# A change to a kernel

A Trainium2 kernel in Tile. Each change is traced through the code before it is run; then its result is given, and at the end why.

## The inputs

From the reference program:

~~~python
D_MODEL = 1024
BATCH = 1
SEQ = 1024
DEPTH = 1
D_HEAD = 64
A_WIDTH = D_MODEL // 4
B_HEADS = (D_MODEL // 2) // D_HEAD
B_WIDTH = B_HEADS * D_HEAD
C_WIDTH = D_MODEL // 4
D_MIX = A_WIDTH + B_WIDTH + C_WIDTH
SPLIT_SIZES = (A_WIDTH, A_WIDTH, A_WIDTH,
               B_WIDTH, B_WIDTH, B_WIDTH,
               C_WIDTH, C_WIDTH)
IN_COLS = sum(SPLIT_SIZES)
DILATED_BRANCHES = ((128, 1), (512, 4), (2048, 16))
BLK = 128
NUM_BUCKETS = 32
MAX_DISTANCE = 2048
SHORT_CONV = 3
CONFORMER_CONV = 31
FFN_CONV = 3
D_FF = ((8 * D_MODEL // 3 + 127) // 128) * 128
EPS = 1e-6
NEG = -1e30
kernel_name = 'hybrid_shortconv_dilatedattn_conformer_trunk'
_drawn_inputs = setup_inputs
def setup_inputs(seed: int = 0) -> dict:
    key = jax.random.key(seed)
    ks = jax.random.split(key, 20)
    f32 = jnp.float32
    def nrm(k, shape, scale):
        return jax.random.normal(k, shape, f32) * scale
    return {
        'x': nrm(ks[0], (BATCH, SEQ, D_MODEL), 1.0),
        'norm_mix_g': 1.0 + nrm(ks[1], (DEPTH, D_MODEL), 0.02),
        'w_in': nrm(ks[2], (DEPTH, D_MODEL, IN_COLS), D_MODEL ** -0.5),
        'conv_a_w': nrm(ks[3], (DEPTH, SHORT_CONV, A_WIDTH), SHORT_CONV ** -0.5),
        'conv_c_w': nrm(ks[4], (DEPTH, CONFORMER_CONV, C_WIDTH), CONFORMER_CONV ** -0.5),
        'conv_c_b': nrm(ks[5], (DEPTH, C_WIDTH), 0.02),
        'ln_c_g': 1.0 + nrm(ks[6], (DEPTH, C_WIDTH), 0.02),
        'ln_c_b': nrm(ks[7], (DEPTH, C_WIDTH), 0.02),
        'out_norm_g': 1.0 + nrm(ks[8], (DEPTH, D_MIX), 0.02),
        'w_out': nrm(ks[9], (DEPTH, D_MIX, D_MODEL), D_MIX ** -0.5),
        'norm_ffn_g': 1.0 + nrm(ks[10], (DEPTH, D_MODEL), 0.02),
        'w_up': nrm(ks[11], (DEPTH, D_MODEL, 2 * D_FF), D_MODEL ** -0.5),
        'conv_f_w': nrm(ks[12], (DEPTH, FFN_CONV, 2 * D_FF), FFN_CONV ** -0.5),
        'w_down': nrm(ks[13], (DEPTH, D_FF, D_MODEL), D_FF ** -0.5),
        'rel_bias': nrm(ks[14], (NUM_BUCKETS, B_HEADS), 0.5),
        'final_g': 1.0 + nrm(ks[15], (D_MODEL,), 0.02),
    }
def setup_inputs(seed=0):
    import zlib
    import numpy as np
    out = dict(_drawn_inputs(seed))
    spreads = {}
    factors = {'conv_c_b': 3.675,
     'ln_c_g': 5.919,
     'ln_c_b': 7.292,
     'out_norm_g': 3.947,
     'norm_ffn_g': 5.157,
     'final_g': 2.867}
    for name, (base, spread) in spreads.items():
        noise = np.random.default_rng([zlib.crc32(name.encode()), seed]).standard_normal(out[name].shape)
        drawn = base * np.exp(spread * noise) if base else spread * noise
        out[name] = __import__('jax').numpy.asarray(drawn.astype(out[name].dtype))
    for name, factor in factors.items():
        out[name] = (out[name] * factor).astype(out[name].dtype)
    return out
~~~

## The kernel

This version passes the check below. Parts that the changes do not touch are left out, as marked.

~~~python
from contextlib import ExitStack
import math
import numpy as np
import concourse.bass as bass
import concourse.tile as tile
from concourse import mybir
F32 = mybir.dt.float32
F32R = mybir.dt.float32r
AF = mybir.ActivationFunctionType
ALU = mybir.AluOpType
P = 128
S = 1024
D = 1024
KT = D // P
TT = S // P
NH = 8
DFF = 2816
FT = DFF // P
EPS = 1e-6
NB = 32
MAXD = 2048
L = 1152
OFF = {}
# ... lines 24 to 28 left out
NPAR = _o
def body(tc, x_t, par, cst, rel, oneh, nlnc, wc, w_cols, wv, w_out, w_up, w_down, out):
    nc = tc.nc
    es = ExitStack()
    V, A, G, T = nc.vector, nc.scalar, nc.gpsimd, nc.tensor
    def pool(name, side=None, space=None, bufs=1):
        kw = dict(name=name, bufs=bufs)
        if space is not None:
            kw["space"] = space
        if side is not None:
            kw["side"] = side
        if space != bass.MemoryType.DRAM:
            kw["reuse_waits"] = "tile"
        cm = tc.tile_pool(**kw)
        return cm, cm.__enter__()
    def close(*cms):
        for cm in cms:
            cm.__exit__(None, None, None)
    PS = bass.MemoryType.PSUM
# ... lines 48 to 50 left out
    c_const, const = pool("const", "left")
    c_w, wp = pool("w", "right")
    def f(ap):
        return ap.bitcast(F32)
    def split(src, hi, lo, lo_eng, g=None):
        if g is None:
            A.copy(hi, src)
            lo_eng.tensor_tensor(out=lo, in0=src, in1=f(hi), op=ALU.subtract)
        else:
            A.activation(out=hi, in_=src, func=AF.Copy, scale=g)
            V.scalar_tensor_tensor(out=lo, in0=src, scalar=g, in1=f(hi),
                                        op0=ALU.mult, op1=ALU.subtract)
    def load_w(src, pl=None, lo_eng=None):
        pl = pl or wp
        raw = wp.tile([P, 1024], F32, name="w_raw", tag="w_raw", bufs=2)
        nc.sync.dma_start(out=raw, in_=src)
        nb = 2 if pl is wp else 3
        hi = pl.tile([P, 1024], F32R, name="w_hi", tag="w_hi", bufs=nb)
        lo = pl.tile([P, 1024], F32R, name="w_lo", tag="w_lo", bufs=nb)
        split(raw, hi, lo, lo_eng or G)
        return hi, lo
    def mm3(ps, whi, wlo, xhi, xlo, start, stop):
        T.matmul(ps, whi, xhi, start=start, stop=False)
        T.matmul(ps, whi, xlo, start=False, stop=False)
        T.matmul(ps, wlo, xhi, start=False, stop=stop)
    pr = const.tile([P, NPAR], F32, name="pr")
    nc.scalar.dma_start(out=pr, in_=par)
    ident = const.tile([P, P], F32, name="ident")
    nc.scalar.dma_start(out=ident, in_=cst)
    ones = const.tile([P, 1], F32, name="ones")
    V.memset(ones, 1.0)
    def col(name, i):
        return pr[:, OFF[name] + i:OFF[name] + i + 1]
    def stat_cols(psum, sq_tiles, scale, eps, nt, pl, tag="mm"):
        st = psum.tile([P, 8], F32, name="st_ps", tag=tag)
        for t in range(nt):
            for i, q in enumerate(sq_tiles):
                T.matmul(st[:, t:t + 1], q[:, t * P:(t + 1) * P], ones,
                         start=(i == 0), stop=(i == len(sq_tiles) - 1))
        c = pl.tile([P, 8], F32, name="st_c", tag="st_c", bufs=4)
        if eps is None:
            V.tensor_scalar(out=c[:, :nt], in0=st[:, :nt], scalar1=scale, scalar2=None, op0=ALU.mult)
        else:
            V.tensor_scalar(out=c[:, :nt], in0=st[:, :nt], scalar1=scale, scalar2=eps,
                            op0=ALU.mult, op1=ALU.add)
            A.activation(out=c[:, :nt], in_=c[:, :nt], func=AF.Sqrt)
            V.reciprocal(out=c[:, :nt], in_=c[:, :nt])
        return c
    n_scr = [0]
    def bcast_rows(psum, c, nrow, pl, tag="mm"):
        tp = psum.tile([P, P], F32, name="tr_ps", tag=tag)
        T.transpose(out=tp[:nrow, :], in_=c[:, :nrow], identity=ident)
        r = pl.tile([16, P], F32, name="tr_r", tag="tr_r", bufs=2)
        V.tensor_copy(r[:nrow], tp[:nrow, :])
        n_scr[0] += 1
        d = dr.tile([nrow, P], F32, name=f"scr{n_scr[0]}")
        nc.sync.dma_start(out=d, in_=r[:nrow])
        return d
    def bcast(psum, c, dst, tag="mm"):
        d = bcast_rows(psum, c, 8, const, tag)
        nc.sync.dma_start(out=dst, in_=d.rearrange("(o a) b -> o (a b)", o=1).broadcast_to([P, S]))
    c_mm, mm = pool("mm", space=PS, bufs=4)
    def mmt(name):
        return mm.tile([P, 1024], F32, name=name, tag="mm")
    c_y, yp = pool("y", "right")
    yb = [yp.tile([P, S], F32, name=f"yb{i}") for i in range(4)]
    c_x, xp = pool("xg", "right")
    xh = [xp.tile([P, S], F32R, name=f"xh{k}") for k in range(KT)]
    xl = [xp.tile([P, S], F32R, name=f"xl{k}") for k in range(KT)]
    r1b = xp.tile([P, S], F32, name="r1b")
    c_a0, a0 = pool("a0", "left")
    c_ev, ev = pool("ev", "left")
    yc = [ev.tile([P, S], F32, name=f"yc{i}") for i in range(2)]
    def evt(name):
        return ev.tile([P, 1054], F32, name=name, tag="ev", bufs=6)
    acc = evt("acc")
    grp = [mmt(f"c{i}") for i in range(3)]
    grp_mm = []
    def group(k, hi, lo):
        for i in range(3):
            b = (k % 2) * 384 + i * P
            for h in range(2):
                hs = slice(h * 512, (h + 1) * 512)
                mm3(grp[i][:, hs], hi[:, b:b + P], lo[:, b:b + P], xh[k][:, hs], xl[k][:, hs],
                    k == 0, k == KT - 1)
    for k in range(KT):
        if k % 2 == 0:
            raw = wp.tile([P, 1024], F32, name="w_raw", tag="w_raw", bufs=2)
            nc.sync.dma_start(out=raw[:, :768].rearrange("p (b c) -> p b c", b=2),
                              in_=wc[k:k + 2].rearrange("b p c -> p b c"))
            hi = wp.tile([P, 1024], F32R, name="w_hi", tag="w_hi", bufs=2)
            lo = wp.tile([P, 1024], F32R, name="w_lo", tag="w_lo", bufs=2)
            split(raw[:, :768], hi[:, :768], lo[:, :768], G)
        xr = yb[k] if k < 4 else (yc[k - 4] if k < 6 else a0.tile([P, S], F32, name="g", tag="g", bufs=2))
        nc.sync.dma_start(out=xr, in_=x_t[k * P:(k + 1) * P, :])
        split(xr, xh[k], xl[k], V, col("g1", k))
        sq = acc if k == 0 else evt("sq")
        A.activation(out=sq[:, :S], in_=xr, func=AF.Square)
# ... lines 149 to 155 left out
        if k == 7:
            r1c = stat_cols(mm, [acc], 1.0 / D, EPS, 8, const)
            r1col = const.tile([P, 8], F32, name="r1col")
            V.tensor_copy(r1col, r1c)
            bcast(mm, r1col, r1b)
            for q in grp_mm:
                group(*q)
    def proj(i, name):
        hi, lo = load_w(w_cols[i])
        ps = mmt(name)
        for k in range(KT):
            for h in range(2):
                hs = slice(h * 512, (h + 1) * 512)
                ks = slice(k * P, (k + 1) * P)
                mm3(ps[:, hs], hi[:, ks], lo[:, ks], xh[k][:, hs], xl[k][:, hs], k == 0, k == KT - 1)
        return ps
    u = [evt("u0"), None]
    PADC = 30
    def c_val(i, ps):
        G.memset(u[i][:, :PADC], 0.0)
        V.tensor_tensor(out=u[i][:, PADC:PADC + S], in0=ps, in1=r1b, op=ALU.mult)
    def c_gate(i, ps):
        t = evt("gt")
        V.tensor_tensor(out=t[:, :S], in0=ps, in1=r1b, op=ALU.mult)
        A.activation(out=t[:, :S], in_=t[:, :S], func=AF.Sigmoid)
        V.tensor_tensor(out=u[i][:, PADC:PADC + S], in0=u[i][:, PADC:PADC + S], in1=t[:, :S], op=ALU.mult)
    def c_conv(i, taps):
        for j in taps:
            if j == 30:
                A.activation(out=yc[i], in_=u[i][:, PADC:PADC + S], func=AF.Identity,
                             scale=col("cwc", 30 * 2 + i), bias=col("cbc", i))
            else:
                V.scalar_tensor_tensor(out=yc[i], in0=u[i][:, j:j + S], scalar=col("cwc", j * 2 + i), in1=yc[i],
                                       op0=ALU.mult, op1=ALU.add)
# ... lines 190 to 195 left out
    vd = dr.tile([TT, P, NH * P], F32, name="vd")
    vps = [mmt(f"v{i}") for i in range(4)]
    for k in range(KT):
        if k % 2 == 0:
            raw = wp.tile([P, 1024], F32, name="w_raw", tag="w_raw", bufs=2)
            nc.sync.dma_start(out=raw.rearrange("p (b c) -> p b c", b=2),
                              in_=wv[k:k + 2].rearrange("b p c -> p b c"))
            hi = wp.tile([P, 1024], F32R, name="w_hi", tag="w_hi", bufs=2)
            lo = wp.tile([P, 1024], F32R, name="w_lo", tag="w_lo", bufs=2)
# ... lines 205 to 211 left out
    NFREE = 30
    for i, j in conv[:NFREE]:
        c_conv(i, (j,))
    for t0 in range(0, TT, 2):
        vts = []
        for t in (t0, t0 + 1):
            pv = vps[t0 // 2][:, (t % 2) * 512:(t % 2) * 512 + 512].rearrange("p (h c) -> p h c", c=64)
            vt = ev.tile([P, 8, 2, 64], F32R, name="vt", tag="fr", bufs=6)
# ... lines 220 to 225 left out
    def conv_rest(n):
        with tc.issue_after(vlast.ins):
            for i, j in conv[cpos[0]:cpos[0] + n]:
                c_conv(i, (j,))
        cpos[0] += n
    cpos = [NFREE]
    fs = dr.tile([NH, P, L], F32, name="fs")
    rel_t = evt("rel_t")[:, :P]
    V.memset(rel_t, 0.0)
    nc.scalar.dma_start(out=rel_t[:NB, :NH], in_=rel)
    def bias_strips():
        for lo_, w in ((0, 512), (512, 512), (1024, 128)):
            fps = mmt("fps")
            oq = evt("oq")
            nc.scalar.dma_start(out=oq[:, :w], in_=oneh[:, lo_:lo_ + w])
            nc.scalar.dma_start(out=oq[:NH, 512:512 + w], in_=nlnc[:, lo_:lo_ + w])
            T.matmul(fps[:, :w], rel_t, oq[:, :w], start=True, stop=True)
            V.scalar_tensor_tensor(out=oq[:NH, 512:512 + w], in0=fps[:NH, :w], scalar=-1.0,
                                   in1=oq[:NH, 512:512 + w], op0=ALU.mult, op1=ALU.add)
            nc.scalar.dma_start(out=fs[:, :, lo_:lo_ + w],
                                in_=oq[:NH, 512:512 + w].rearrange("h (o l) -> h o l", o=1).broadcast_to([NH, P, w]))
    def sumsq(tiles, pl_tile):
        a = pl_tile("ss_a")
        for i, t in enumerate(tiles):
            if i == 0:
                A.activation(out=a[:, :S], in_=t, func=AF.Square)
            else:
                s = pl_tile("ss_s")
                A.activation(out=s[:, :S], in_=t, func=AF.Square)
                V.tensor_tensor(out=a[:, :S], in0=a[:, :S], in1=s[:, :S], op=ALU.add)
        return a
    qk = [dr.tile([2, P, S], F32, name=f"qk{i}") for i in range(8)]
    def proj_qk(i, pos, tmp=None):
        ps = proj(pos, "qk")
        t = tmp[0] if tmp else evt("qt")
        if i < 4:
            V.scalar_tensor_tensor(out=t[:, :S], in0=ps, scalar=-0.125, in1=r1b, op0=ALU.mult, op1=ALU.mult)
        else:
            V.tensor_tensor(out=t[:, :S], in0=ps, in1=r1b, op=ALU.mult)
        if tmp:
            hi, lo = tmp[1:]
        else:
            hi = ev.tile([P, S], F32R, name="q_hi", tag="fr", bufs=6)
            lo = ev.tile([P, S], F32R, name="q_lo", tag="fr", bufs=6)
        split(t[:, :S], hi, lo, V)
        nc.sync.dma_start(out=qk[i][0], in_=f(hi))
        nc.sync.dma_start(out=qk[i][1], in_=f(lo))
    yd = [dr.tile([P, S], F32, name=f"yd{i}") for i in range(4)]
    def a_gate(i):
        t = evt("ah")
        V.tensor_tensor(out=t[:, :S], in0=proj(1 + 3 * i, "ah"), in1=r1b, op=ALU.mult)
        G.tensor_tensor(out=t[:, :S], in0=t[:, :S], in1=r1b, op=ALU.mult)
        return t
    def a_conv(i, t):
        pd = evt("pd")
        G.memset(pd[:, :2], 0.0)
        V.tensor_tensor(out=pd[:, 2:2 + S], in0=proj(2 + 3 * i, "ac"), in1=t[:, :S], op=ALU.mult)
        A.activation(out=t[:, :S], in_=pd[:, 2:2 + S], func=AF.Copy, scale=col("cwa", 2 * 2 + i))
        for j in (1, 0):
            V.scalar_tensor_tensor(out=t[:, :S], in0=pd[:, j:j + S], scalar=col("cwa", j * 2 + i),
                                   in1=t[:, :S], op0=ALU.mult, op1=ALU.add)
        G.tensor_tensor(out=t[:, :S], in0=t[:, :S], in1=r1b, op=ALU.mult)
    def a_out(i, t):
        V.tensor_tensor(out=yb[i], in0=proj(3 + 3 * i, "ab"), in1=t[:, :S], op=ALU.mult)
    def group_norm(ys, ids, a):
        c = stat_cols(mm, [a], 1.0 / 256, EPS, 8, const)
        rb = evt("gn_r")
        bcast(mm, c, rb[:, :S])
        for y_, i in zip(ys, ids):
            V.scalar_tensor_tensor(out=y_, in0=y_, scalar=col("gout", i), in1=rb[:, :S],
                                   op0=ALU.mult, op1=ALU.mult)
            nc.sync.dma_start(out=yd[i % 4], in_=y_)
# ... lines 298 to 300 left out
    a_conv(0, t0)
# ... lines 302 to 304 left out
    lna = evt("ln_a")
    V.tensor_tensor(out=lna[:, :S], in0=yc[0], in1=yc[1], op=ALU.add)
    t1 = a_gate(1)
    a_conv(1, t1)
    a_out(1, t1)
    c = stat_cols(mm, [lna], 1.0 / 256, None, 8, const)
    lnm = evt("ln_m")
    bcast(mm, c, lnm[:, :S])
    aa = sumsq(yb[:2], evt)
    proj_qk(0, 7)
    group_norm(yb[:2], (0, 1), aa)
    for i in (0, 1):
        V.tensor_tensor(out=yc[i], in0=yc[i], in1=lnm[:, :S], op=ALU.subtract)
    a = sumsq(yc, evt)
    proj_qk(4, 8)
    bias_strips()
    c = stat_cols(mm, [a], 1.0 / 256, EPS, 8, const)
    lnr = evt("ln_r")
    bcast(mm, c, lnr[:, :S])
    for i in (0, 1):
        V.scalar_tensor_tensor(out=yc[i], in0=yc[i], scalar=col("lng", i), in1=lnr[:, :S],
                               op0=ALU.mult, op1=ALU.mult)
        A.activation(out=yc[i], in_=yc[i], func=AF.Silu, bias=col("lnb", i))
    ac = sumsq(yc, evt)
    proj_qk(1, 9)
    proj_qk(5, 10, (yb[2], yb[3].bitcast(F32R), yb[2].bitcast(F32R)))
    group_norm(yc, (6, 7), ac)
    close(c_ev, c_mm)
    c_a1, a1 = pool("a1", "left")
    c_ps, psS = pool("psS", space=PS, bufs=1)
    c_ps2, psL = pool("psL", space=PS, bufs=1)
    c_pt, psT = pool("psT", space=PS, bufs=2)
    c_pv, psV = pool("psV", space=PS, bufs=2)
    c_pf, psF = pool("psF", space=PS, bufs=1)
    def load_head(h):
        j, s = h // 2, (h % 2) * 64
        sa = a0.tile([P, S], F32R, name="sa", tag="sa", bufs=2)
        sb = a0.tile([P, S], F32R, name="sb", tag="sb", bufs=2)
        sm = a0.tile([P, S], F32R, name="sm", tag="sm", bufs=2)
        g = a0.tile([P, S], F32, name="g", tag="g", bufs=2)
        vv = a0.tile([P, TT, P], F32R, name="vv", tag="vv", bufs=2)
        for dst, src in ((sa, qk[j][0:1]), (sb, qk[j][1:2])):
            G.dma_start(out=dst, in_=src[:, s:s + 64, :].broadcast_to([2, 64, S]))
        G.dma_start(out=sm, in_=qk[4 + j][:, s:s + 64, :])
        fv = fs[h].rearrange("p l -> (p l)")[127:127 + P * (L - 1)].rearrange("(p l) -> p l", p=P)
        nc.sync.dma_start(out=g, in_=fv[:, :S])
        G.dma_start(out=vv, in_=vd[:, :, h * P:(h + 1) * P].rearrange("t p c -> p t c"))
        return sa, sb, sm, g, vv
    NPT = 3
    pth = [a1.tile([P, 4 * P], F32R, name=f"pth{i}") for i in range(NPT)]
    ptl = [a1.tile([P, 4 * P], F32R, name=f"ptl{i}") for i in range(NPT)]
    NPZ = 2
    pzh = [a1.tile([P, 4 * P], F32R, name=f"pzh{i}") for i in range(NPZ)]
    pzl = [a1.tile([P, 4 * P], F32R, name=f"pzl{i}") for i in range(NPZ)]
# ... lines 359 to 361 left out
    den = [a1.tile([P, 16], F32, name=f"den{j}") for j in range(4)]
    mn = a1.tile([P, 64], F32, name="mn")
    SEG = {0: [256], 1: [256], 2: [384], 3: [512], 4: [512, 256], 5: [512, 256], 6: [512, 384], 7: [512, 512]}
    heads = {0: load_head(0), 1: load_head(1)}
    def score(h, qi):
        sa, sb, sm, g, _ = heads[h]
        n = (qi + 1) * P
        if qi < 4:
            ps = psS.tile([P, 512], F32, name="s_ps", tag="s_ps")
        else:
            ps = psL.tile([P, 1024], F32, name="l_ps", tag="l_ps")
        o = 0
        for w in SEG[qi]:
            T.matmul(ps[:, o:o + w], sa[:, qi * P:(qi + 1) * P], sm[:, o:o + w], start=True, stop=False)
            T.matmul(ps[:, o:o + w], sb[:, qi * P:(qi + 1) * P], sm[:, o:o + w], start=False, stop=True)
            o += w
        p = a1.tile([P, (qi // 2 + 1) * 256], F32, name=f"p{qi // 2}", tag=f"p{qi // 2}", bufs=2)
        ix = h * 8 + qi
        m0 = 896 - P * qi
        V.tensor_tensor_reduce(out=p[:, :n], in0=ps[:, :n], in1=g[:, m0:m0 + n], op0=ALU.add, op1=ALU.min,
                               scale=1.0, scalar=3e38, accum_out=mn[:, ix:ix + 1])
        dc = (h % 2) * 8 + qi
        A.activation(out=p[:, :n], in_=p[:, :n], func=AF.Exp, scale=-1.0, bias=mn[:, ix:ix + 1],
                     accum_out=den[h // 2][:, dc:dc + 1])
        return p
    pvt = {}
    def t_chunk(h, pi, k0):
        p0, p1 = prob.get((h, 2 * pi)), prob.get((h, 2 * pi + 1))
        last = k0 == 2 * pi
        bl = [(p0, k0), (p1, k0)] + ([] if last else [(p0, k0 + 1)]) + [(p1, k0 + 1)]
        tp = psT.tile([P, 512], F32, name="t_ps", tag="t_ps")
        for i, (p, kj) in enumerate(bl):
            T.transpose(out=tp[:, i * P:(i + 1) * P], in_=p[:, kj * P:(kj + 1) * P], identity=ident)
        n = len(bl) * P
        if last:
            i = cnt["pz"] % NPZ
            cnt["pz"] += 1
            th, tl, o = pzh[i], pzl[i], P
        else:
            i = cnt["pt"] % NPT
            cnt["pt"] += 1
            th, tl, o = pth[i], ptl[i], 0
        A.copy(th[:, o:o + n], tp[:, :n])
        V.tensor_tensor(out=tl[:, o:o + n], in0=tp[:, :n], in1=f(th[:, o:o + n]), op=ALU.subtract)
        return h, pi, k0, th, tl
    def pv_chunk(h, pi, k0, th, tl):
        nk = 2 * pi + 2
        last = k0 == 2 * pi
        if pi % 2 == 0 and k0 == 0:
            pvt[h] = psV.tile([P, 512], F32, name="pv_ps", tag="pv_ps")
        ov = pvt[h][:, (pi % 2) * 256:(pi % 2) * 256 + 256]
        vv = heads[h][4]
        for kj in (k0, k0 + 1):
            w = vv[:, kj, :]
            for ii, t in enumerate((th, tl)):
                if not last:
                    r = t[:, (kj - k0) * 256:(kj - k0) * 256 + 256]
                elif kj == k0:
                    r = t[:, P:3 * P]
                else:
                    z = t[:, :P]
                    r = bass.AP(tensor=z.tensor, offset=z.offset, ap=[z.ap[0], [3 * P, 2], [1, P]])
                T.matmul(ov, w, r, start=(kj == 0 and ii == 0), stop=(kj == nk - 1 and ii == 1))
        if pi % 2 == 1 and last:
            pv = pvt[h]
            s, o = (0, 64) if h % 2 == 0 else (64, 0)
            tmp = a1.tile([P, 512], F32, name="pv_t", tag="pv_t", bufs=2)
            A.copy(tmp[s:s + 64, :], pv[o:o + 64, :])
            hs = slice((pi // 2) * 512, (pi // 2) * 512 + 512)
            V.tensor_tensor(out=yb[h // 2][s:s + 64, hs], in0=pv[s:s + 64, :], in1=tmp[s:s + 64, :], op=ALU.add)
            if pi == 3 and h % 2 == 1:
                finish_pair(h // 2)
    def pair_den(j):
        V.reciprocal(out=den[j], in_=den[j])
        d = bcast_rows(psT, den[j], 16, const, tag="t_ps")
        rb = a1.tile([P, S], F32, name="rden", tag="rden", bufs=1)
        for z in range(2):
            nc.sync.dma_start(out=rb[z * 64:(z + 1) * 64, :],
                              in_=d[z * 8:(z + 1) * 8].rearrange("(o a) b -> o (a b)", o=1).broadcast_to([64, S]))
        return rb
    def finish_pair(j):
        V.tensor_tensor(out=yb[j], in0=yb[j], in1=rden.pop(j), op=ALU.mult)
    rden = {}
    def more_qk():
        for i, pos in ((2, 11), (6, 12), (3, 13), (7, 14)):
            whi, wlo = load_w(w_cols[pos])
            for h in range(2):
                hs = slice(h * 512, (h + 1) * 512)
                ps = psF.tile([P, 512], F32, name="f_ps", tag="f_ps")
                for k in range(KT):
                    ks = slice(k * P, (k + 1) * P)
                    mm3(ps, whi[:, ks], wlo[:, ks], xh[k][:, hs], xl[k][:, hs], k == 0, k == KT - 1)
                    yield 1
                t = a1.tile([P, 512], F32, name="f_t", tag="f_t", bufs=1)
                if i < 4:
                    V.scalar_tensor_tensor(out=t, in0=ps, scalar=-0.125, in1=r1b[:, hs], op0=ALU.mult, op1=ALU.mult)
                else:
                    V.tensor_tensor(out=t, in0=ps, in1=r1b[:, hs], op=ALU.mult)
                hi = a1.tile([P, 512], F32R, name="f_hi", tag="f_hi", bufs=1)
                lo = a1.tile([P, 512], F32R, name="f_lo", tag="f_lo", bufs=1)
                split(t, hi, lo, G)
                nc.sync.dma_start(out=qk[i][0][:, hs], in_=f(hi))
                nc.sync.dma_start(out=qk[i][1][:, hs], in_=f(lo))
    fill = more_qk()
    fill_done = []
    yh, yl = [None] * 8, [None] * 8
    later = {}
    def post_a():
        later["yhl"], yp2 = pool("yhl", "right")
        for i in range(8):
            yh[i] = yp2.tile([P, S], F32R, name=f"yh{i}")
            yl[i] = yp2.tile([P, S], F32R, name=f"yl{i}")
        for i in (6, 7, 0, 1):
            t = wp.tile([P, 1024], F32, name="w_raw", tag="w_raw", bufs=2)
            nc.sync.dma_start(out=t, in_=yd[i % 4])
            yield
            split(t, yh[i], yl[i], V)
            yield
    def filler(n):
        for _ in range(n):
            if next(fill, 0) == 0:
                fill_done.append(1)
                return
    prob = {}
    chunks = [(h, pi, k0) for h in range(NH) for pi in range(4) for k0 in range(0, 2 * pi + 2, 2)]
    AHEAD, LAG = 3, 2
    due = {}
    for i, (h, pi, k0) in enumerate(chunks):
# ... lines 490 to 492 left out
    def emit_scores(i):
        for h, qi in due.get(i, ()):
            prob[h, qi] = score(h, qi)
    emit_scores(-1)
    pend = []
    post = None
    NF = 64
    done = 0
    for i, ch in enumerate(chunks):
        emit_scores(i)
        want = min(NF, (i + 1) * 3 // 2)
        filler((want - done + 1) // 2)
        pend.append(t_chunk(*ch))
        if ch[1:] == (3, 6) and ch[0] % 2 == 1:
            rden[ch[0] // 2] = pair_den(ch[0] // 2)
        filler((want - done) - (want - done + 1) // 2)
        done = want
        if i == 45:
            filler(1)
            close(c_x)
            post = post_a()
        if len(pend) > LAG:
            pv_chunk(*pend.pop(0))
        if i % 10 == 3 and 10 < i < 70:
            heads[i // 10 + 1] = load_head(i // 10 + 1)
        if post is not None and i % 2:
            next(post, None)
    for q in pend:
        pv_chunk(*q)
        next(post, None)
    for _ in post:
        pass
    close(c_pf, c_pv, c_pt, c_ps2, c_ps)
    c_mm, mm = pool("mm3", space=PS, bufs=4)
    close(c_a1, c_a0)
    c_h, hp = pool("h2", "left")
    hh_ = [hp.tile([P, S], F32R, name=f"hh{k}") for k in range(KT)]
    hl_ = [hp.tile([P, S], F32R, name=f"hl{k}") for k in range(KT)]
    r2b = hp.tile([P, S], F32, name="r2b")
    c_e3, e3 = pool("e3", "left")
    rbb = e3.tile([P, S], F32, name="rbb")
    acc2 = e3.tile([P, S], F32, name="acc2")
    def out_mm(ps, w, ks):
        for k in ks:
            for h in range(2):
                hs = slice(h * 512, (h + 1) * 512)
                kk = slice(k * P, (k + 1) * P)
                mm3(ps[:, hs], w[0][:, kk], w[1][:, kk], yh[k][:, hs], yl[k][:, hs],
                    k == ks[0], k == ks[-1])
    AC, BB = (6, 7, 0, 1), (2, 3, 4, 5)
    wo = {d: load_w(w_out[d]) for d in (0, 1)}
    pac, pbb = {}, {}
    for d in (0, 1):
        pac[d] = mmt("oac")
        out_mm(pac[d], wo[d], AC)
    for j in range(4):
        split(yb[j], yh[2 + j], yl[2 + j], V, col("gout", 2 + j))
    ssb = None
    for j in range(4):
        s_ = e3.tile([P, S], F32, name="sq2", tag="sq2", bufs=2)
        A.activation(out=s_, in_=yb[j], func=AF.Square)
        if ssb is None:
            ssb = s_
        else:
            V.tensor_tensor(out=ssb, in0=ssb, in1=s_, op=ALU.add)
    x2d = [dr.tile([P, S], F32, name=f"x2d{d}") for d in range(8)]
    for d in range(8):
        if d > 1:
            wo[d] = load_w(w_out[d])
            pac[d] = mmt("oac")
            out_mm(pac[d], wo[d], AC)
        pbb[d] = mmt("obb")
        out_mm(pbb[d], wo[d], BB)
        if d == 0:
            st = stat_cols(mm, [ssb], 1.0 / 512, EPS, 8, const)
            bcast(mm, st, rbb)
        xr = e3.tile([P, S], F32, name="xr2", tag="xr2", bufs=2)
        nc.sync.dma_start(out=xr, in_=x_t[d * P:(d + 1) * P, :])
        xb = e3.tile([P, S], F32, name="xb2", tag="xb2", bufs=1)
        V.tensor_tensor(out=xb, in0=pbb[d], in1=rbb, op=ALU.mult)
        V.tensor_tensor(out=xr, in0=pac[d], in1=xr, op=ALU.add)
        V.tensor_tensor(out=xr, in0=xr, in1=xb, op=ALU.add)
        nc.sync.dma_start(out=x2d[d], in_=xr)
        split(xr, hh_[d], hl_[d], V, col("g2", d))
        if d == 0:
            A.activation(out=acc2, in_=xr, func=AF.Square)
        else:
            sq = e3.tile([P, S], F32, name="sq2", tag="sq2", bufs=2)
            A.activation(out=sq, in_=xr, func=AF.Square)
            V.tensor_tensor(out=acc2, in0=acc2, in1=sq, op=ALU.add)
    close(c_e3, later["yhl"], c_y)
    c_act, ap_ = pool("act", "right")
    act = [ap_.tile([P, S], F32, name=f"act{j}") for j in range(FT)]
    c_ea, eap = pool("ea", "right")
    c_u, up = pool("u", "left")
    NU = 2
    ut = [up.tile([P, S + 2], F32, name=f"ut{i}") for i in range(NU)]
# ... lines 590 to 592 left out
    def up_mm(ps, w, k):
        for h in range(2):
            hs = slice(h * 512, (h + 1) * 512)
            kk = slice(k * P, (k + 1) * P)
            mm3(ps[:, hs], w[0][:, kk], w[1][:, kk], hh_[k][:, hs], hl_[k][:, hs], k == 0, k == KT - 1)
    def up_post(ps, m):
        t = ut[iu[0] % NU]
        iu[0] += 1
        V.tensor_tensor(out=t[:, 2:], in0=ps, in1=r2b, op=ALU.mult)
        c = up.tile([P, S], F32, name="cv", tag="cv", bufs=2)
        A.activation(out=c, in_=t[:, 2:], func=AF.Copy, scale=col("cwf", 2 * 44 + m))
        for j in (1, 0):
            V.scalar_tensor_tensor(out=c, in0=t[:, j:j + S], scalar=col("cwf", j * 44 + m), in1=c,
                                   op0=ALU.mult, op1=ALU.add)
        return c
    for j in range(FT):
        wg, wl_ = load_w(w_up[2 * j]), load_w(w_up[2 * j + 1])
        pg, pl_ = mmt("pg"), mmt("pl")
        if j == 0:
            for k in range(KT):
                up_mm(pg, wg, k)
                up_mm(pl_, wl_, k)
            c = stat_cols(mm, [acc2], 1.0 / D, EPS, 8, const)
            bcast(mm, c, r2b)
        else:
            for k in range(KT):
                up_mm(pg, wg, k)
            for k in range(KT):
                up_mm(pl_, wl_, k)
        cg = up_post(pg, j)
        A.activation(out=cg, in_=cg, func=AF.Silu)
        cv = up_post(pl_, FT + j)
        V.tensor_tensor(out=act[j], in0=cg, in1=cv, op=ALU.mult)
    close(c_u, c_h, c_mm)
    c_dn, dn = pool("dn", "left")
    c_dp, dps = pool("dps", space=PS)
    LAG = 3
    NBUF = LAG + 1
    def wd_tiles(kt, h):
        hs = slice(h * 512, (h + 1) * 512)
        raw = wp.tile([P, D], F32, name="w_raw", tag="w_raw", bufs=2)
        nc.sync.dma_start(out=raw, in_=w_down[kt * P:(kt + 1) * P, :])
        early = h == 0 and kt < 2
        pl, tg, nb = (wp, "w", 2) if early else (dn, "wd", NBUF)
        wh = pl.tile([P, D], F32R, name=f"{tg}_hi", tag=f"{tg}_hi", bufs=nb)
        wl = pl.tile([P, D], F32R, name=f"{tg}_lo", tag=f"{tg}_lo", bufs=nb)
        split(raw, wh, wl, V if kt % 4 == 3 or early else G)
        pl, nb = (eap, 1) if h == 0 and kt == 0 else (dn, NBUF)
        ah = pl.tile([P, 512], F32R, name="a_hi", tag="a_hi", bufs=nb)
        al = pl.tile([P, 512], F32R, name="a_lo", tag="a_lo", bufs=nb)
        split(act[kt][:, hs], ah, al, V)
        return wh, wl, ah, al
    def finalize(h, x3, acc3):
        hs = slice(h * 512, (h + 1) * 512)
        st = dps.tile([P, 512], F32, name="st3", tag="d_ps7")
        for t in range(4):
            T.matmul(st[:, t:t + 1], acc3[:, t * P:(t + 1) * P], ones, start=True, stop=True)
        c = const.tile([P, 8], F32, name="st_c", tag="st_c", bufs=4)
        V.tensor_scalar(out=c[:, :4], in0=st[:, :4], scalar1=1.0 / D, scalar2=EPS, op0=ALU.mult, op1=ALU.add)
        A.activation(out=c[:, :4], in_=c[:, :4], func=AF.Sqrt)
        V.reciprocal(out=c[:, :4], in_=c[:, :4])
        rp = dps.tile([P, 512], F32, name="rp3", tag="d_ps7")
        for t in range(4):
            T.matmul(rp[:, t * P:(t + 1) * P], c[:, t:t + 1].broadcast_to([P, P]), ident, start=True, stop=True)
        r3 = dn.tile([P, 512], F32, name="r3", tag="r3", bufs=1)
# ... lines 658 to 662 left out
    for h in range(2):
        hs = slice(h * 512, (h + 1) * 512)
        ps = {}
        tiles = {}
        def dmm(d, kt):
            if d not in ps:
                ps[d] = dps.tile([P, 512], F32, name=f"d_ps{d}", tag=f"d_ps{d}")
            wh, wl, ah, al = tiles[kt]
            ds = slice(d * P, (d + 1) * P)
            mm3(ps[d], wh[:, ds], wl[:, ds], ah, al, kt == 0, kt == FT - 1)
# ... lines 673 to 686 left out
        acc3 = dn.tile([P, 512], F32, name="acc3", tag="acc3", bufs=2)
        for d in range(8):
            for kt in range(FT - LAG, FT):
                dmm(d, kt)
            t = dn.tile([P, 512], F32, name=f"x3_{d}", tag=f"x3_{d}")
# ... lines 692 to 695 left out
            else:
                sq = dn.tile([P, 512], F32, name="sq3", tag="sq3", bufs=2)
# ... lines 698 to 705 left out
def _consts():
    d = 1023 - np.arange(L)
    dd = np.maximum(d, 0)
    me = NB // 2
    big = me + (np.log(np.maximum(dd, 1) / me) / math.log(MAXD / me) * (NB - me)).astype(np.int64)
    bucket = np.where(dd < me, dd, np.minimum(big, NB - 1))
    oneh = np.zeros((P, L), np.float32)
    oneh[bucket, np.arange(L)] = 1.0
    c = ((d <= 128).astype(int) + ((d % 4 == 0) & (d <= 512)) + (d % 16 == 0)) * (d >= 0)
    nl = np.where(c > 0, -np.log(np.maximum(c, 1)), 1e30).astype(np.float32)
    return oneh, np.ascontiguousarray(np.broadcast_to(nl, (NH, L)))
def _layout(x, norm_mix_g, w_in, conv_a_w, conv_c_w, conv_c_b, ln_c_g, ln_c_b, out_norm_g, w_out,
            norm_ffn_g, w_up, conv_f_w, w_down, rel_bias, final_g):
    asc = np.ascontiguousarray
    def cols(v):
        v = np.asarray(v)
        n = v.shape[-1] // P
        return v.reshape(-1, n, P).transpose(2, 0, 1).reshape(P, -1)
    par = np.concatenate([cols(a) for a in (norm_mix_g[0], out_norm_g[0], norm_ffn_g[0], final_g, conv_a_w[0],
                                            conv_c_w[0], conv_c_b[0], ln_c_g[0], ln_c_b[0], conv_f_w[0])], axis=1)
    def tiles(w):
        n = w.shape[1] // P
        return w.reshape(KT, P, n, P).transpose(2, 1, 0, 3).reshape(n, P, KT * P)
    wi = np.asarray(w_in[0])
    t = tiles(wi)
    first = np.concatenate([wi[:, 2304:2432], wi[:, 2560:2688], wi[:, 2432:2560]], axis=1).reshape(KT, P, 384)
    order = [21] + [0, 4, 2, 1, 5, 3] + [6, 10, 7, 11, 8, 12, 9, 13]
    wu = tiles(np.asarray(w_up[0]))
    wu = wu.reshape(2, FT, P, 1024).transpose(1, 0, 2, 3).reshape(2 * FT, P, 1024)
    oneh, nlnc = _consts()
    return [asc(np.asarray(x)[0].T), asc(par), np.eye(P, dtype=np.float32), asc(rel_bias), oneh, nlnc,
            asc(first), asc(t[order]), asc(wi[:, 1792:2304].reshape(KT, P, 512)),
            asc(tiles(np.asarray(w_out[0]))), asc(wu), asc(w_down[0])]
def kernel(**inputs):
    import concourse.bacc as bacc
    from concourse.bass_utils import run_bass_kernel_spmd
    arrs = _layout(**{k: np.asarray(v) for k, v in inputs.items()})
    nc = bacc.Bacc("TRN2", target_bir_lowering=False, num_devices=1)
    arrays, aps = {}, []
    for i, a in enumerate(arrs):
        arrays[f"in{i}"] = a
        aps.append(nc.dram_tensor(f"in{i}", a.shape, mybir.dt.from_np(a.dtype), kind="ExternalInput").ap())
    aps.append(nc.dram_tensor("out_0_dram", (D, S), F32, kind="ExternalOutput").ap())
    with tile.TileContext(nc, schedule_with_timeline_sim=True) as tc:
        body(tc, *aps)
    r = run_bass_kernel_spmd(nc, [arrays], core_ids=[0])
    return np.ascontiguousarray(r.results[0]["out_0_dram"].T)[None]
~~~

## The check

Each version is built for the chip and then run in the instruction-level simulator with its race detector on. The run must end, and the outputs must be finite and agree with the reference within bounds. A version can fail by a data race, a semaphore race, a deadlock, NaN or inf, wrong values, a read of memory that it has not written, or a refusal by the build. The simulator fills memory that was never written with NaN and refuses most reads of bytes that still belong to an earlier tile. Tile gives a tile its slot at its first write; tiles of one tag take their slots in the order in which the code first writes them, while other ready work may be reordered; a deadlock over slots is found when the kernel is built.

## Change 1, to the kernel above

~~~diff
--- before.py
+++ after.py
@@ -81,13 +81,13 @@
     V.memset(ones, 1.0)
     def col(name, i):
         return pr[:, OFF[name] + i:OFF[name] + i + 1]
-    def stat_cols(psum, sq_tiles, scale, eps, nt, pl, tag="mm"):
+    def stat_mm(psum, sq, nt, tag="mm"):
         st = psum.tile([P, 8], F32, name="st_ps", tag=tag)
         for t in range(nt):
-            for i, q in enumerate(sq_tiles):
-                T.matmul(st[:, t:t + 1], q[:, t * P:(t + 1) * P], ones,
-                         start=(i == 0), stop=(i == len(sq_tiles) - 1))
-        c = pl.tile([P, 8], F32, name="st_c", tag="st_c", bufs=4)
+            T.matmul(st[:, t:t + 1], sq[:, t * P:(t + 1) * P], ones, start=True, stop=True)
+        return st
+    def stat_fin(st, scale, eps, nt):
+        c = const.tile([P, 8], F32, name="st_c", tag="st_c", bufs=4)
         if eps is None:
             V.tensor_scalar(out=c[:, :nt], in0=st[:, :nt], scalar1=scale, scalar2=None, op0=ALU.mult)
         else:
@@ -106,9 +106,10 @@
         d = dr.tile([nrow, P], F32, name=f"scr{n_scr[0]}")
         nc.sync.dma_start(out=d, in_=r[:nrow])
         return d
+    def row_to(d, dst):
+        nc.sync.dma_start(out=dst, in_=d.rearrange("(o a) b -> o (a b)", o=1).broadcast_to([P, S]))
     def bcast(psum, c, dst, tag="mm"):
-        d = bcast_rows(psum, c, 8, const, tag)
-        nc.sync.dma_start(out=dst, in_=d.rearrange("(o a) b -> o (a b)", o=1).broadcast_to([P, S]))
+        row_to(bcast_rows(psum, c, 8, const, tag), dst)
     c_mm, mm = pool("mm", space=PS, bufs=4)
     def mmt(name):
         return mm.tile([P, 1024], F32, name=name, tag="mm")
@@ -154,12 +155,13 @@
                 group(*q)
             grp_mm = []
         if k == 7:
-            r1c = stat_cols(mm, [acc], 1.0 / D, EPS, 8, const)
+            r1c = stat_fin(stat_mm(mm, acc, 8), 1.0 / D, EPS, 8)
             r1col = const.tile([P, 8], F32, name="r1col")
             V.tensor_copy(r1col, r1c)
             bcast(mm, r1col, r1b)
             for q in grp_mm:
                 group(*q)
+    hooks = {}
     def proj(i, name):
         hi, lo = load_w(w_cols[i])
         ps = mmt(name)
@@ -168,7 +170,17 @@
                 hs = slice(h * 512, (h + 1) * 512)
                 ks = slice(k * P, (k + 1) * P)
                 mm3(ps[:, hs], hi[:, ks], lo[:, ks], xh[k][:, hs], xl[k][:, hs], k == 0, k == KT - 1)
+            for fn in hooks.pop(k, ()):
+                fn()
         return ps
+    def hook(k, fn):
+        hooks.setdefault(k, []).append(fn)
+    def stat_hook(sq, scale, eps, k0, k1, then):
+        box = {}
+        def first():
+            box["c"] = stat_fin(stat_mm(mm, sq, 8), scale, eps, 8)
+        hook(k0, first)
+        hook(k1, lambda: then(bcast_rows(mm, box["c"], 8, const)))
     u = [evt("u0"), None]
     PADC = 30
     def c_val(i, ps):
@@ -233,17 +245,16 @@
     rel_t = evt("rel_t")[:, :P]
     V.memset(rel_t, 0.0)
     nc.scalar.dma_start(out=rel_t[:NB, :NH], in_=rel)
-    def bias_strips():
-        for lo_, w in ((0, 512), (512, 512), (1024, 128)):
-            fps = mmt("fps")
-            oq = evt("oq")
-            nc.scalar.dma_start(out=oq[:, :w], in_=oneh[:, lo_:lo_ + w])
-            nc.scalar.dma_start(out=oq[:NH, 512:512 + w], in_=nlnc[:, lo_:lo_ + w])
-            T.matmul(fps[:, :w], rel_t, oq[:, :w], start=True, stop=True)
-            V.scalar_tensor_tensor(out=oq[:NH, 512:512 + w], in0=fps[:NH, :w], scalar=-1.0,
-                                   in1=oq[:NH, 512:512 + w], op0=ALU.mult, op1=ALU.add)
-            nc.scalar.dma_start(out=fs[:, :, lo_:lo_ + w],
-                                in_=oq[:NH, 512:512 + w].rearrange("h (o l) -> h o l", o=1).broadcast_to([NH, P, w]))
+    def bias_strip(lo_, w):
+        fps = mmt("fps")
+        oq = evt("oq")
+        nc.scalar.dma_start(out=oq[:, :w], in_=oneh[:, lo_:lo_ + w])
+        nc.scalar.dma_start(out=oq[:NH, 512:512 + w], in_=nlnc[:, lo_:lo_ + w])
+        T.matmul(fps[:, :w], rel_t, oq[:, :w], start=True, stop=True)
+        V.scalar_tensor_tensor(out=oq[:NH, 512:512 + w], in0=fps[:NH, :w], scalar=-1.0,
+                               in1=oq[:NH, 512:512 + w], op0=ALU.mult, op1=ALU.add)
+        nc.scalar.dma_start(out=fs[:, :, lo_:lo_ + w],
+                            in_=oq[:NH, 512:512 + w].rearrange("h (o l) -> h o l", o=1).broadcast_to([NH, P, w]))
     def sumsq(tiles, pl_tile):
         a = pl_tile("ss_a")
         for i, t in enumerate(tiles):
@@ -287,17 +298,11 @@
         G.tensor_tensor(out=t[:, :S], in0=t[:, :S], in1=r1b, op=ALU.mult)
     def a_out(i, t):
         V.tensor_tensor(out=yb[i], in0=proj(3 + 3 * i, "ab"), in1=t[:, :S], op=ALU.mult)
-    def group_norm(ys, ids, a):
-        c = stat_cols(mm, [a], 1.0 / 256, EPS, 8, const)
-        rb = evt("gn_r")
-        bcast(mm, c, rb[:, :S])
-        for y_, i in zip(ys, ids):
-            V.scalar_tensor_tensor(out=y_, in0=y_, scalar=col("gout", i), in1=rb[:, :S],
-                                   op0=ALU.mult, op1=ALU.mult)
-            nc.sync.dma_start(out=yd[i % 4], in_=y_)
     conv_rest(7)
     t0 = a_gate(0)
     conv_rest(6)
+    for k, (lo_, w) in ((1, (0, 512)), (3, (512, 512)), (5, (1024, 128))):
+        hook(k, lambda lo_=lo_, w=w: bias_strip(lo_, w))
     a_conv(0, t0)
     conv_rest(6)
     a_out(0, t0)
@@ -306,29 +311,35 @@
     V.tensor_tensor(out=lna[:, :S], in0=yc[0], in1=yc[1], op=ALU.add)
     t1 = a_gate(1)
     a_conv(1, t1)
+    lnm = evt("ln_m")
+    stat_hook(lna, 1.0 / 256, None, 0, 2, lambda d: row_to(d, lnm[:, :S]))
     a_out(1, t1)
-    c = stat_cols(mm, [lna], 1.0 / 256, None, 8, const)
-    lnm = evt("ln_m")
-    bcast(mm, c, lnm[:, :S])
     aa = sumsq(yb[:2], evt)
-    proj_qk(0, 7)
-    group_norm(yb[:2], (0, 1), aa)
     for i in (0, 1):
         V.tensor_tensor(out=yc[i], in0=yc[i], in1=lnm[:, :S], op=ALU.subtract)
     a = sumsq(yc, evt)
+    def norm_a(d):
+        rb = evt("gn_r")
+        row_to(d, rb[:, :S])
+        for i in (0, 1):
+            V.scalar_tensor_tensor(out=yb[i], in0=yb[i], scalar=col("gout", i), in1=rb[:, :S],
+                                   op0=ALU.mult, op1=ALU.mult)
+            nc.sync.dma_start(out=yd[i], in_=yb[i])
+    stat_hook(aa, 1.0 / 256, EPS, 4, 6, norm_a)
+    proj_qk(0, 7)
+    lnr = evt("ln_r")
+    stat_hook(a, 1.0 / 256, EPS, 0, 2, lambda d: row_to(d, lnr[:, :S]))
     proj_qk(4, 8)
-    bias_strips()
-    c = stat_cols(mm, [a], 1.0 / 256, EPS, 8, const)
-    lnr = evt("ln_r")
-    bcast(mm, c, lnr[:, :S])
     for i in (0, 1):
         V.scalar_tensor_tensor(out=yc[i], in0=yc[i], scalar=col("lng", i), in1=lnr[:, :S],
                                op0=ALU.mult, op1=ALU.mult)
         A.activation(out=yc[i], in_=yc[i], func=AF.Silu, bias=col("lnb", i))
+        nc.sync.dma_start(out=yd[2 + i], in_=yc[i])
     ac = sumsq(yc, evt)
     proj_qk(1, 9)
+    rcd = []
+    stat_hook(ac, 1.0 / 256, EPS, 3, 5, rcd.append)
     proj_qk(5, 10, (yb[2], yb[3].bitcast(F32R), yb[2].bitcast(F32R)))
-    group_norm(yc, (6, 7), ac)
     close(c_ev, c_mm)
     c_a1, a1 = pool("a1", "left")
     c_ps, psS = pool("psS", space=PS, bufs=1)
@@ -462,26 +473,54 @@
                 split(t, hi, lo, G)
                 nc.sync.dma_start(out=qk[i][0][:, hs], in_=f(hi))
                 nc.sync.dma_start(out=qk[i][1][:, hs], in_=f(lo))
-    fill = more_qk()
-    fill_done = []
     yh, yl = [None] * 8, [None] * 8
+    xp2 = []
     later = {}
-    def post_a():
-        later["yhl"], yp2 = pool("yhl", "right")
-        for i in range(8):
-            yh[i] = yp2.tile([P, S], F32R, name=f"yh{i}")
-            yl[i] = yp2.tile([P, S], F32R, name=f"yl{i}")
-        for i in (6, 7, 0, 1):
+    AC, BB = (6, 7, 0, 1), (2, 3, 4, 5)
+    def load_half(i):
+        raw = wp.tile([P, 1024], F32, name="w_raw", tag="w_raw", bufs=2)
+        nc.sync.dma_start(out=raw[:, :512], in_=w_out[i])
+        whi = wp.tile([P, 1024], F32R, name="w_hi", tag="w_hi", bufs=2)
+        wlo = wp.tile([P, 1024], F32R, name="w_lo", tag="w_lo", bufs=2)
+        split(raw[:, :512], whi[:, :512], wlo[:, :512], G)
+        return whi, wlo
+    def out_ac():
+        close(c_x)
+        later["xp"], px = pool("xp", "right")
+        later["yac"], pa = pool("yac", "right")
+        for i in AC:
+            yh[i] = pa.tile([P, S], F32R, name=f"yh{i}")
+            yl[i] = pa.tile([P, S], F32R, name=f"yl{i}")
+        rcb = pa.tile([P, S], F32, name="rcb")
+        row_to(rcd[0], rcb)
+        for d in range(8):
+            xp2.append(px.tile([P, S], F32, name=f"xp{d}"))
+            nc.sync.dma_start(out=xp2[d], in_=x_t[d * P:(d + 1) * P, :])
+        for i in AC:
             t = wp.tile([P, 1024], F32, name="w_raw", tag="w_raw", bufs=2)
             nc.sync.dma_start(out=t, in_=yd[i % 4])
-            yield
+            if i >= 6:
+                V.scalar_tensor_tensor(out=t, in0=t, scalar=col("gout", i), in1=rcb, op0=ALU.mult, op1=ALU.mult)
             split(t, yh[i], yl[i], V)
-            yield
+            for _ in range(5):
+                yield 0
+        for d in range(8):
+            whi, wlo = load_half(2 * d)
+            for h in range(2):
+                hs = slice(h * 512, (h + 1) * 512)
+                ps = psF.tile([P, 512], F32, name="f_ps", tag="f_ps")
+                for n, k in enumerate(AC):
+                    ks = slice(n * P, (n + 1) * P)
+                    mm3(ps, whi[:, ks], wlo[:, ks], yh[k][:, hs], yl[k][:, hs], n == 0, n == 3)
+                    yield 1
+                V.tensor_tensor(out=xp2[d][:, hs], in0=ps, in1=xp2[d][:, hs], op=ALU.add)
+    def both():
+        yield from more_qk()
+        yield from out_ac()
+    fill = both()
     def filler(n):
         for _ in range(n):
-            if next(fill, 0) == 0:
-                fill_done.append(1)
-                return
+            next(fill, None)
     prob = {}
     chunks = [(h, pi, k0) for h in range(NH) for pi in range(4) for k0 in range(0, 2 * pi + 2, 2)]
     AHEAD, LAG = 3, 2
@@ -495,33 +534,23 @@
             prob[h, qi] = score(h, qi)
     emit_scores(-1)
     pend = []
-    post = None
-    NF = 64
     done = 0
     for i, ch in enumerate(chunks):
         emit_scores(i)
-        want = min(NF, (i + 1) * 3 // 2)
+        want = (i + 1) * 3 // 2 if i < 43 else 64 + (i - 42) * 2
         filler((want - done + 1) // 2)
         pend.append(t_chunk(*ch))
         if ch[1:] == (3, 6) and ch[0] % 2 == 1:
             rden[ch[0] // 2] = pair_den(ch[0] // 2)
         filler((want - done) - (want - done + 1) // 2)
         done = want
-        if i == 45:
-            filler(1)
-            close(c_x)
-            post = post_a()
         if len(pend) > LAG:
             pv_chunk(*pend.pop(0))
         if i % 10 == 3 and 10 < i < 70:
             heads[i // 10 + 1] = load_head(i // 10 + 1)
-        if post is not None and i % 2:
-            next(post, None)
     for q in pend:
         pv_chunk(*q)
-        next(post, None)
-    for _ in post:
-        pass
+    filler(1000)
     close(c_pf, c_pv, c_pt, c_ps2, c_ps)
     c_mm, mm = pool("mm3", space=PS, bufs=4)
     close(c_a1, c_a0)
@@ -530,22 +559,13 @@
     hl_ = [hp.tile([P, S], F32R, name=f"hl{k}") for k in range(KT)]
     r2b = hp.tile([P, S], F32, name="r2b")
     c_e3, e3 = pool("e3", "left")
+    close(later["yac"])
+    c_yb, ybp = pool("ybl", "right")
     rbb = e3.tile([P, S], F32, name="rbb")
     acc2 = e3.tile([P, S], F32, name="acc2")
-    def out_mm(ps, w, ks):
-        for k in ks:
-            for h in range(2):
-                hs = slice(h * 512, (h + 1) * 512)
-                kk = slice(k * P, (k + 1) * P)
-                mm3(ps[:, hs], w[0][:, kk], w[1][:, kk], yh[k][:, hs], yl[k][:, hs],
-                    k == ks[0], k == ks[-1])
-    AC, BB = (6, 7, 0, 1), (2, 3, 4, 5)
-    wo = {d: load_w(w_out[d]) for d in (0, 1)}
-    pac, pbb = {}, {}
-    for d in (0, 1):
-        pac[d] = mmt("oac")
-        out_mm(pac[d], wo[d], AC)
     for j in range(4):
+        yh[2 + j] = ybp.tile([P, S], F32R, name=f"yh{2 + j}")
+        yl[2 + j] = ybp.tile([P, S], F32R, name=f"yl{2 + j}")
         split(yb[j], yh[2 + j], yl[2 + j], V, col("gout", 2 + j))
     ssb = None
     for j in range(4):
@@ -557,30 +577,29 @@
             V.tensor_tensor(out=ssb, in0=ssb, in1=s_, op=ALU.add)
     x2d = [dr.tile([P, S], F32, name=f"x2d{d}") for d in range(8)]
     for d in range(8):
-        if d > 1:
-            wo[d] = load_w(w_out[d])
-            pac[d] = mmt("oac")
-            out_mm(pac[d], wo[d], AC)
-        pbb[d] = mmt("obb")
-        out_mm(pbb[d], wo[d], BB)
+        whi, wlo = load_half(2 * d + 1)
+        ps = mmt("ob")
+        for n, k in enumerate(BB):
+            ks = slice(n * P, (n + 1) * P)
+            for h in range(2):
+                hs = slice(h * 512, (h + 1) * 512)
+                mm3(ps[:, hs], whi[:, ks], wlo[:, ks], yh[k][:, hs], yl[k][:, hs], n == 0, n == 3)
+            if d == 2 and n == 0:
+                bcast(mm, stb, rbb)
+        if d == 1:
+            stb = stat_fin(stat_mm(mm, ssb, 8), 1.0 / 512, EPS, 8)
+        xb = e3.tile([P, S], F32, name="xb2", tag="xb2", bufs=2)
+        V.tensor_tensor(out=xb, in0=ps, in1=rbb, op=ALU.mult)
+        G.tensor_tensor(out=xb, in0=xb, in1=xp2[d], op=ALU.add)
+        nc.sync.dma_start(out=x2d[d], in_=xb)
+        split(xb, hh_[d], hl_[d], V, col("g2", d))
         if d == 0:
-            st = stat_cols(mm, [ssb], 1.0 / 512, EPS, 8, const)
-            bcast(mm, st, rbb)
-        xr = e3.tile([P, S], F32, name="xr2", tag="xr2", bufs=2)
-        nc.sync.dma_start(out=xr, in_=x_t[d * P:(d + 1) * P, :])
-        xb = e3.tile([P, S], F32, name="xb2", tag="xb2", bufs=1)
-        V.tensor_tensor(out=xb, in0=pbb[d], in1=rbb, op=ALU.mult)
-        V.tensor_tensor(out=xr, in0=pac[d], in1=xr, op=ALU.add)
-        V.tensor_tensor(out=xr, in0=xr, in1=xb, op=ALU.add)
-        nc.sync.dma_start(out=x2d[d], in_=xr)
-        split(xr, hh_[d], hl_[d], V, col("g2", d))
-        if d == 0:
-            A.activation(out=acc2, in_=xr, func=AF.Square)
+            A.activation(out=acc2, in_=xb, func=AF.Square)
         else:
             sq = e3.tile([P, S], F32, name="sq2", tag="sq2", bufs=2)
-            A.activation(out=sq, in_=xr, func=AF.Square)
+            A.activation(out=sq, in_=xb, func=AF.Square)
             V.tensor_tensor(out=acc2, in0=acc2, in1=sq, op=ALU.add)
-    close(c_e3, later["yhl"], c_y)
+    close(c_e3, c_yb, later["xp"], c_y)
     c_act, ap_ = pool("act", "right")
     act = [ap_.tile([P, S], F32, name=f"act{j}") for j in range(FT)]
     c_ea, eap = pool("ea", "right")
@@ -605,6 +624,11 @@
             V.scalar_tensor_tensor(out=c, in0=t[:, j:j + S], scalar=col("cwf", j * 44 + m), in1=c,
                                    op0=ALU.mult, op1=ALU.add)
         return c
+    def up_tail(j, pg, pl_):
+        cg = up_post(pg, j)
+        A.activation(out=cg, in_=cg, func=AF.Silu)
+        cv = up_post(pl_, FT + j)
+        V.tensor_tensor(out=act[j], in0=cg, in1=cv, op=ALU.mult)
     for j in range(FT):
         wg, wl_ = load_w(w_up[2 * j]), load_w(w_up[2 * j + 1])
         pg, pl_ = mmt("pg"), mmt("pl")
@@ -612,17 +636,20 @@
             for k in range(KT):
                 up_mm(pg, wg, k)
                 up_mm(pl_, wl_, k)
-            c = stat_cols(mm, [acc2], 1.0 / D, EPS, 8, const)
-            bcast(mm, c, r2b)
+            st2 = stat_fin(stat_mm(mm, acc2, 8), 1.0 / D, EPS, 8)
         else:
             for k in range(KT):
                 up_mm(pg, wg, k)
+                if j == 1 and k == 0:
+                    bcast(mm, st2, r2b)
+            if j == 1:
+                up_tail(0, *hold)
             for k in range(KT):
                 up_mm(pl_, wl_, k)
-        cg = up_post(pg, j)
-        A.activation(out=cg, in_=cg, func=AF.Silu)
-        cv = up_post(pl_, FT + j)
-        V.tensor_tensor(out=act[j], in0=cg, in1=cv, op=ALU.mult)
+        if j == 0:
+            hold = pg, pl_
+        else:
+            up_tail(j, pg, pl_)
     close(c_u, c_h, c_mm)
     c_dn, dn = pool("dn", "left")
     c_dp, dps = pool("dps", space=PS)
@@ -733,9 +760,11 @@
     wu = tiles(np.asarray(w_up[0]))
     wu = wu.reshape(2, FT, P, 1024).transpose(1, 0, 2, 3).reshape(2 * FT, P, 1024)
     oneh, nlnc = _consts()
+    wo = tiles(np.asarray(w_out[0])).reshape(KT, P, KT, P)[:, :, [6, 7, 0, 1, 2, 3, 4, 5], :]
+    wo = wo.reshape(KT, P, 2, 512).transpose(0, 2, 1, 3).reshape(2 * KT, P, 512)
     return [asc(np.asarray(x)[0].T), asc(par), np.eye(P, dtype=np.float32), asc(rel_bias), oneh, nlnc,
             asc(first), asc(t[order]), asc(wi[:, 1792:2304].reshape(KT, P, 512)),
-            asc(tiles(np.asarray(w_out[0]))), asc(wu), asc(w_down[0])]
+            asc(wo), asc(wu), asc(w_down[0])]
 def kernel(**inputs):
     import concourse.bacc as bacc
     from concourse.bass_utils import run_bass_kernel_spmd
~~~

### Trace

**1. Hunks in order.**
- `stat_cols` splits into `stat_mm` (PSUM tag `mm`) and `stat_fin` (tag `st_c`, 4 slots).
- `bcast` splits out `row_to`.
- The k == 7 call uses the new pair. `hooks`, `hook` and `stat_hook` run callbacks inside `proj`.
- `bias_strips` becomes `bias_strip`, hooked into `a_conv(0)`.
- `group_norm` is removed. `lnm`, `gn_r`, `lnr` and `rcd` are filled from hooks, and `yd` is written at new places.
- `post_a` becomes `out_ac`, a continuation of the fill generator. It uses pools `xp` and `yac`, psF, and `load_half`.
- The `want` schedule changes.
- Pool `ybl` is added. In the output loop, `stb` is made at d == 1 and `bcast(mm, stb, rbb)` runs at d == 2; `xb2` has two buffers.
- The up loop defers `up_tail(0)` to j == 1.
- `_layout` reorders `w_out` into 16 halves of [128, 512].

**2. Statistics helpers.** Every old call passed a list of one tile, so `start=True, stop=True` per column is the same matmul sequence as i == 0 in a list of one. `const` was the pool in every call. `row_to` holds the same DMA as before. This closes on the text.

**3. Hooks in the projections.** Does each hook fire before its result is read?
- `hooks.pop(k, ())` fires at the next `proj`. The strips at k = 1, 3, 5 fire in `a_conv(0)`'s projection. `rel_t` was written by `memset` and a DMA earlier in the code.
- `lnm`: hooks 0 and 2 fire inside `a_out(1, t1)`'s `proj`, after `lna` is written. The subtraction into `yc` comes afterwards in code, so it sees a written `lnm`.
- `aa`: hooks 4 and 6 fire in `proj_qk(0, 7)`. `norm_a` allocates `gn_r`, writes it by `row_to`, then reads it.
- `lnr`: hooks 0 and 2 fire in `proj_qk(4, 8)`, before the scaling of `yc`.
- `ac`: hooks 3 and 5 fire in `proj_qk(5, 10, ...)`, and `rcd` receives the DRAM row tile. All are popped in time.

**4. Slots under the hooks.** Can the `mm` tag deadlock inside a `proj`? The projection holds one slot of four. A strip, `st_ps` or `tr_ps` takes another and frees it after one Vector reader, which does not depend on the projection finishing. The `ev` tag has six slots: at `a_conv(0)`, `u0`, `u1`, `rel_t`, `ah` and `pd` leave one for `oq`, and each `oq` is freed by its own DMA out. The later ones (among them `lna`, `lnm`, `ss_a`, `ss_s`, `qt`, `gn_r`) are likely released in time by their readers. No cycle shows in the printed lines.

**5. The fill generator.** `more_qk` yields 4 × 2 × 8 = 64 times. At i = 42, `want` = 43·3//2 = 64; at i = 43 it is 66. The 65th `next` emits the final tail stores of `qk[7]` and enters `out_ac`, which closes `c_x`. `load_head(6)`, the first to need `qk[3]` and `qk[7]`, is emitted at i = 53, after those stores. From then on 37 × 2 = 74 calls run to i = 79 against 20 + 64 = 84 yields; `filler(1000)` emits the rest, and `next(fill, None)` tolerates exhaustion.

**6. Space and pool order.** `xg` held 16 × 4 KiB + 4 KiB = 68 KiB. `xp` (32) plus `yac` (8 × 4 + 4 = 36) is also 68 KiB, and `c_x` is on top of the right side. `yac` closes before `ybl` (32 KiB) opens. `e3` is now 8 + 8 + 8 = 24 KiB instead of 28. The later closes, `c_yb`, `xp`, `c_y`, follow stack order. Space does not grow.

**7. A and C halves.** The `yd[2 + i]` stores hold unnormalised `yc`. `out_ac` multiplies by `col("gout", i)` and `rcb`, which `row_to(rcd[0], rcb)` has already written. `load_half(2 * d)` takes blocks 6, 7, 0, 1 in that order, matching `AC`. The reshape (KT, P, 2, 512) transposed to (0, 2, 1, 3) gives index 2d + half, as read. `f_ps` is one 2 KiB bank, restarted at n == 0. Vector adds it to `xp2[d]`, which was loaded by DMA earlier in code.

**8. The output loop, first trips.** Who writes `rbb` before its first read?
- `rbb = e3.tile([P, S], F32, name="rbb")` only names the tile.
- d = 0: `load_half(1)`, eight `mm3` calls into `ob`. The conditions `d == 2 and n == 0` and `d == 1` are both false. Then `V.tensor_tensor(out=xb, in0=ps, in1=rbb, op=ALU.mult)` is emitted. No instruction so far writes `rbb`.
- d = 1: eight `mm3` calls, then `stb` is formed, then the same multiply reads `rbb` again. It is still unwritten.
- d = 2: after n == 0, `bcast(mm, stb, rbb)` issues the first DMA into `rbb`. The multiply of d = 2 is the first one with a written operand.
- d = 7: `rbb` is written; nothing is amiss there.

Could the scheduler move the DMA ahead of the first two reads? Dependences are taken from the traced order: the reads of d = 0 and 1 come first, so the later DMA is a write after those reads and must follow them. Reordering of ready work cannot turn this into write-before-read.

Does the memory hold anything by accident? `e3` lies on the left, over bytes used earlier by `a0` or `a1`, so `rbb` stands on bytes of earlier tiles or on bytes never written. Neither is the broadcast reciprocal root.

**9. Is the deferral held back as in the up loop?** There, `hold = pg, pl_` at j == 0 postpones the reader: `up_tail(0, *hold)` follows `bcast(mm, st2, r2b)` of j == 1. In the output loop no such holding exists: the multiply stands unconditionally in each d. The finding stands.

**10. The up loop.** First writes on `mm`: `pg0`, `pl0`, `st_ps`, `pg1`, `tr_ps`, `pl1`. The fifth takes the slot `st_ps` gave up after `stat_fin`; `pl1` can take `tr_ps`'s slot or one freed by `up_tail(0)`, emitted before it. `r2b` is written before `up_post` reads it. Weight tiles of j = 0 are freed by Tensor work that waits on nothing later. This closes.

**11. Engine legality.** `G.tensor_tensor(out=xb, in0=xb, in1=xp2[d])` touches SBUF only, as the Trainium skill's PSUM page demands of GpSimd. The products in PSUM go through Vector, with one PSUM operand each.

**12. Weighing.** One fault was found, and it holds on every schedule: the d = 0 and d = 1 multiplies read `rbb` two trips before its only write. It should show as a read of memory that was never written or still belongs to another tile. A build-time stop is a lesser possibility, since a tile gets its slot at its first write and this one is read earlier. NaN would be only the consequence of the same read.

Verdict before the run: it reads memory that it has not written, or goes out of bounds (chance of passing: 3 in 100).

### Result

The version read memory that it had not written, or went out of bounds.

~~~text
RuntimeError: Attempt to read data for sbuf tensor rbb_3653 (id: 390) accessed memory that's potentially conflicting with
  - qt_1395 (line 126, 
~~~

## Trying a fix

Step 8 found it: `rbb_3653` (id 390) is `rbb`, first read at d == 0, two trips before its DMA. The bytes last belonged to `qt_1395`, the `qt` tile from `evt` (line 126), where the message is cut. The first two tails must follow the broadcast.

~~~diff
--- before.py
+++ after.py
@@ -577,4 +577,5 @@
             V.tensor_tensor(out=ssb, in0=ssb, in1=s_, op=ALU.add)
     x2d = [dr.tile([P, S], F32, name=f"x2d{d}") for d in range(8)]
+    held = []
     for d in range(8):
         whi, wlo = load_half(2 * d + 1)
@@ -589,15 +590,20 @@
         if d == 1:
             stb = stat_fin(stat_mm(mm, ssb, 8), 1.0 / 512, EPS, 8)
-        xb = e3.tile([P, S], F32, name="xb2", tag="xb2", bufs=2)
-        V.tensor_tensor(out=xb, in0=ps, in1=rbb, op=ALU.mult)
-        G.tensor_tensor(out=xb, in0=xb, in1=xp2[d], op=ALU.add)
-        nc.sync.dma_start(out=x2d[d], in_=xb)
-        split(xb, hh_[d], hl_[d], V, col("g2", d))
-        if d == 0:
-            A.activation(out=acc2, in_=xb, func=AF.Square)
-        else:
-            sq = e3.tile([P, S], F32, name="sq2", tag="sq2", bufs=2)
-            A.activation(out=sq, in_=xb, func=AF.Square)
-            V.tensor_tensor(out=acc2, in0=acc2, in1=sq, op=ALU.add)
+        held.append((d, ps))
+        if d < 2:
+            continue
+        for e, po in held:
+            xb = e3.tile([P, S], F32, name="xb2", tag="xb2", bufs=2)
+            V.tensor_tensor(out=xb, in0=po, in1=rbb, op=ALU.mult)
+            G.tensor_tensor(out=xb, in0=xb, in1=xp2[e], op=ALU.add)
+            nc.sync.dma_start(out=x2d[e], in_=xb)
+            split(xb, hh_[e], hl_[e], V, col("g2", e))
+            if e == 0:
+                A.activation(out=acc2, in_=xb, func=AF.Square)
+            else:
+                sq = e3.tile([P, S], F32, name="sq2", tag="sq2", bufs=2)
+                A.activation(out=sq, in_=xb, func=AF.Square)
+                V.tensor_tensor(out=acc2, in0=acc2, in1=sq, op=ALU.add)
+        held = []
     close(c_e3, c_yb, later["xp"], c_y)
     c_act, ap_ = pool("act", "right")
~~~

All reads of `rbb` now follow `bcast(mm, stb, rbb)` in the code. The new risk is PSUM: `ob` 0, `ob` 1, `st_ps` and `ob` 2 fill the four `mm` slots, then `tr_ps` takes the one that `stat_fin` frees from `st_ps`. `ob` 3 follows tail 0, so no cycle forms. SBUF totals are unchanged. What remains is a fault later in the program that the stopped run never reached; the printed code shows none. Chance of passing: 88 in 100.

The patched version passed the check.

The run confirms that no read of `rbb` now precedes its broadcast and that the slots suffice; the patched version was not run on a chip. The patch cures the fault. Trips 0 and 1 hold two of the four `mm` slots, and their tails wait for trip 2's broadcast. Moving statistic and broadcast into trip 1 would hold one. "The bytes last belonged to `qt_1395`" goes too far: the message is cut after that name and may name more tiles.

## Why change 1 failed

The simulator refuses most reads of bytes that still belong to an earlier tile, this one among them; the check's text gives the rule. Before the change, `bcast(mm, st, rbb)` at `d == 0` stood ahead of that trip's multiply.

A chip would be harmed too (not run): by the code, `x2d[0]`, `x2d[1]` and the statistic in `acc2` would be built from stale bytes.

The trace in hindsight. The real cause was reached. Step 8 decided it by running trips 0, 1 and 2 and asking who writes `rbb` first; step 9 confirmed that the holding used in the up loop had no counterpart here. Steps 8 and 9 hold. Step 8 left open which earlier tile might lie under `rbb`; the message names `qt`, a tile of the closed pool `ev`, which the step had not listed. The doubt in step 12 about a stop during the build is settled: the read itself was refused. Step 12 also puts both reads two trips before the write; the read of `d == 1` is only one trip before it. Slot and pool claims in steps 4 and 6 rest partly on left-out lines; the patched version keeps the lines they speak of and passed.

To carry over. When a change delays the write of a shared broadcast tile to a later loop trip, run the earlier trips by hand and check that each reader of the tile is held back as well.
